# A change to a kernel

A Trainium2 kernel in Tile. Each change is traced through the code before it is run; then its result is given, and at the end why.

## The inputs

From the reference program:

~~~python
D_MODEL = 1024
BATCH = 1
SEQ = 2048
DEPTH = 1
D_MIX = D_MODEL
HEAD_DIM = 64
N_Q_HEADS = 8
N_KV_HEADS = 2
Q_PER_KV = N_Q_HEADS // N_KV_HEADS
D_ATTN = N_Q_HEADS * HEAD_DIM
D_CONV = D_MIX - D_ATTN
CONV_WIDTH = 31
WINDOW = 128
BLOCK = 128
N_BUCKETS = 32
MAX_EXACT = N_BUCKETS // 2
MAX_DISTANCE = 128
D_FF = int(math.ceil(8 * D_MODEL / 3 / 256) * 256)
EPS = 1e-6
D_Q = N_Q_HEADS * HEAD_DIM
D_KV = N_KV_HEADS * HEAD_DIM
D_IN = D_Q + 2 * D_KV + 2 * D_CONV
kernel_name = "hymba_conformer_swa_sink_hybrid"
_drawn_inputs = setup_inputs
def setup_inputs(seed: int = 0) -> dict:
    key = jax.random.key(seed)
    ks = jax.random.split(key, 20)
    f = jnp.float32
    nrm = lambda k, shp, sc: jax.random.normal(k, shp, f) * sc
    gain = lambda k, n: 1.0 + 0.05 * jax.random.normal(k, (n,), f)
    return {
        "x": jax.random.normal(ks[0], (BATCH, SEQ, D_MODEL), f),
        "mix_pre_g": gain(ks[1], D_MODEL),
        "mix_post_g": gain(ks[2], D_MODEL),
        "ffn_pre_g": gain(ks[3], D_MODEL),
        "ffn_post_g": gain(ks[4], D_MODEL),
        "w_in": nrm(ks[5], (D_MODEL, D_IN), D_MODEL ** -0.5),
        "conv_dw": nrm(ks[6], (CONV_WIDTH, D_CONV), CONV_WIDTH ** -0.5),
        "conv_dw_b": nrm(ks[7], (D_CONV,), 0.02),
        "conv_ln_g": gain(ks[8], D_CONV),
        "conv_ln_b": nrm(ks[9], (D_CONV,), 0.02),
        "w_conv_pw": nrm(ks[10], (D_CONV, D_CONV), D_CONV ** -0.5),
        "attn_sinks": nrm(ks[11], (N_Q_HEADS,), 0.5),
        "rel_bias": nrm(ks[12], (N_BUCKETS, N_Q_HEADS), 0.5),
        "w_out": nrm(ks[13], (D_MIX, D_MODEL), D_MIX ** -0.5),
        "w_gate": nrm(ks[14], (D_MODEL, D_FF), D_MODEL ** -0.5),
        "w_up": nrm(ks[15], (D_MODEL, D_FF), D_MODEL ** -0.5),
        "w_down": nrm(ks[16], (D_FF, D_MODEL), D_FF ** -0.5),
    }
def setup_inputs(seed=0):
    import zlib
    import numpy as np
    out = dict(_drawn_inputs(seed))
    spreads = {}
    factors = {'conv_ln_b': 3.676, 'attn_sinks': 8.0}
    for name, (base, spread) in spreads.items():
        noise = np.random.default_rng([zlib.crc32(name.encode()), seed]).standard_normal(out[name].shape)
        drawn = base * np.exp(spread * noise) if base else spread * noise
        out[name] = __import__('jax').numpy.asarray(drawn.astype(out[name].dtype))
    for name, factor in factors.items():
        out[name] = (out[name] * factor).astype(out[name].dtype)
    return out
~~~

## The kernel

This version passes the check below.

~~~python
import math
from contextlib import ExitStack
import numpy as np
import concourse.bacc as bacc
import concourse.bass as bass
import concourse.tile as tile
from concourse import bass_utils, mybir
from concourse._compat import with_exitstack
from concourse.masks import make_identity
F32 = mybir.dt.float32
F32R = mybir.dt.float32r
BF16 = mybir.dt.bfloat16
I32 = mybir.dt.int32
AF = mybir.ActivationFunctionType
ALU = mybir.AluOpType
PSUM = bass.MemoryType.PSUM
DRAM = bass.MemoryType.DRAM
S = 2048
D = 1024
DFF = 2816
P = 128
T = 512
NT = S // T
KC = D // P
NF = DFF // P
TAPS = 31
HALO = TAPS - 1
EPS = 1e-6
NEG = -1e30
W3 = 3 * P
@with_exitstack
def layer_kernel(ctx, tc, x, cols, rows, sinks, relb, onehot, exch, w_in, w_pw, w_out, w_gate, w_up, w_down, out):
    nc = tc.nc
    ctx.enter_context(nc.allow_non_contiguous_dma(reason="broadcast and skewed constant loads"))
    cst = ctx.enter_context(tc.tile_pool(name="cst", bufs=1))
    sb = ctx.enter_context(tc.tile_pool(name="sb", bufs=1))
    ps = ctx.enter_context(tc.tile_pool(name="ps", bufs=1, space=PSUM))
    dr = ctx.enter_context(tc.tile_pool(name="dr", bufs=1, space=DRAM))
    uid = [0]
    def nm(s):
        uid[0] += 1
        return f"{s}_{uid[0]}"
    def f4(shape=(P, D), dt=F32):
        return sb.tile(list(shape), dt, tag="f4", name=nm("f4"), bufs=10)
    def hl():
        return sb.tile([P, 2, T], F32R, tag="hl", name=nm("hl"), bufs=16)
    def mid(shape=(P, 2, T), dt=F32R):
        return sb.tile(list(shape), dt, tag="mid", name=nm("mid"), bufs=8)
    def f2(shape=(P, T), dt=F32):
        return sb.tile(list(shape), dt, tag="f2", name=nm("f2"), bufs=8)
    def sm(n, dt=F32):
        return sb.tile([P, n], dt, tag="sm", name=nm("sm"), bufs=24)
    def bank(tag, bufs):
        return ps.tile([P, T], F32, tag=tag, name=nm(tag), bufs=bufs)
    mm = lambda: bank("mm", 3)
    tr = lambda: bank("tr", 2)
    dn = lambda: bank("dn", 2)
    cv = lambda: bank("cv", 1)
    act = nc.scalar.activation
    stt = nc.vector.scalar_tensor_tensor
    vtt = nc.vector.tensor_tensor
    vts = nc.vector.tensor_scalar
    ptt = nc.gpsimd.tensor_tensor
    mat = nc.tensor.matmul
    def weight(src):
        raw = sb.tile([P, D], F32, tag="raw", name=nm("raw"), bufs=3)
        nc.sync.dma_start(raw, src)
        w = sb.tile([P, 2, D], F32R, tag="w", name=nm("w"), bufs=3)
        act(w[:, 0], raw, AF.Copy)
        ptt(w[:, 1], raw, w[:, 0].bitcast(F32), ALU.subtract)
        return w
    def rsqrt(ssq, n, mean_over):
        v = sm(n)
        y = sm(n)
        t = sm(n)
        vts(v, ssq, 1.0 / mean_over, EPS, ALU.mult, ALU.add)
        vts(y.bitcast(I32), v.bitcast(I32), 1, None, ALU.logical_shift_right)
        vts(y.bitcast(I32), y.bitcast(I32), -1, 0x5F3759DF, ALU.mult, ALU.add)
        for _ in range(3):
            vtt(t, y, y, ALU.mult)
            stt(t, v, -0.5, t, ALU.mult, ALU.mult)
            stt(y, t, 1.5, y, ALU.add, ALU.mult)
        return y
    def three(o, pairs):
        n = 3 * len(pairs)
        i = 0
        for (sh, sl), (mh, ml) in pairs:
            for a, b in ((sh, mh), (sh, ml), (sl, mh)):
                mat(o, a, b, start=i == 0, stop=i == n - 1)
                i += 1
    ident = cst.tile([P, P], F32, name="ident")
    make_identity(nc, ident)
    NCOL = cols.shape[1]
    colt = cst.tile([P, NCOL], F32, name="colt")
    nc.sync.dma_start(colt, cols)
    g_pre = colt[:, 0:8]
    g_ffn = colt[:, 8:16]
    dwb = colt[:, 16:20]
    ln_g = colt[:, 20:24]
    ln_b = colt[:, 24:28]
    dw = colt[:, 28 : 28 + 4 * TAPS].rearrange("p (c j) -> p c j", c=4)
    half = cst.tile([P, 4 * TAPS + 8], F32, name="half")
    dwh = half[:, : 4 * TAPS].rearrange("p (c j) -> p c j", c=4)
    vts(dwh, dw, 0.5, None, ALU.mult)
    lnh = half[:, 4 * TAPS :]
    vts(lnh, colt[:, 20:28], 0.5, None, ALU.mult)
    snk = cst.tile([P, 8], F32, name="snk")
    nc.sync.dma_start(snk, sinks.partition_broadcast(P))
    nsnk = cst.tile([P, 8], F32, name="nsnk")
    vts(nsnk, snk, -1.0, None, ALU.mult)
    mixT = dr.tile([KC, P, S], F32, name="mixT")
    h_scr = dr.tile([S, D], F32, name="h_scr")
    flip = f2((P, P))
    nc.sync.dma_start(flip, exch)
    rel = cst.tile([33, 8], F32, name="rel")
    nc.vector.memset(rel, 1.0)
    nc.sync.dma_start(rel[0:32], relb)
    oh = f2((P, W3))
    nc.sync.dma_start(oh[0:33], onehot)
    pb = tr()
    mat(pb[0:8, 0:W3], rel, oh[0:33], start=True, stop=True)
    bs = f2((P, W3))
    nc.vector.tensor_copy(bs[0:8], pb[0:8, 0:W3])
    b_scr = dr.tile([8, W3], F32, name="b_scr")
    nc.sync.dma_start(b_scr, bs[0:8])
    bias = []
    for g in range(2):
        t = mid((P, 4, 256), F32)
        rev = f4()
        src = b_scr[4 * g : 4 * g + 4]
        nc.sync.dma_start(
            rev.rearrange("p (h k) -> p h k", h=4),
            bass.AP(tensor=src.tensor, offset=src.offset, ap=[[1, P], [W3, 4], [1, 256]]),
        )
        for n in range(2):
            o = tr()
            mat(o, flip, rev[:, n * T : (n + 1) * T], start=True, stop=True)
            nc.vector.tensor_copy(t.rearrange("p h k -> p (h k)")[:, n * T : (n + 1) * T], o)
        bias.append(t)
    kz = []
    for g in range(2):
        o = 64 * (1 - g)
        row = []
        for _ in range(2):
            k = mid((P, T + P), F32R)
            nc.gpsimd.memset(k[o : o + 64].bitcast(F32), 0.0)
            nc.gpsimd.memset(k[64 * g : 64 * g + 64, 0:P].bitcast(F32), 0.0)
            row.append(k)
        kz.append(row)
    vtok = mid((P, 5, P), F32)
    glu = [[None] * 4 for _ in range(NT)]
    def stage_a(t):
        xs = []
        ssq = sm(4)
        for s in range(4):
            xt = f4()
            r0 = t * T + s * P
            nc.sync.dma_start(xt, x[r0 : r0 + P])
            j = f2((P, D), BF16)
            act(j, xt, AF.Square, accum_out=ssq[:, s : s + 1])
            xs.append(xt)
        r = rsqrt(ssq, 4, D)
        for s in range(4):
            act(xs[s], xs[s], AF.Copy, scale=r[:, s : s + 1])
        hn = transpose_split(xs, g_pre)
        def proj(u):
            w = weight(w_in[u]).rearrange("p a (k c) -> p a k c", c=P)
            o = mm()
            three(o, [((w[:, 0, k], w[:, 1, k]), (hn[k][:, 0], hn[k][:, 1])) for k in range(KC)])
            return o
        for c in range(4):
            og = proj(2 * c)
            th = f2()
            act(th, og, AF.Tanh, scale=0.5)
            oa = proj(2 * c + 1)
            g = sb.tile([P, HALO + T], F32, tag="glu", name=nm("glu"), bufs=5)
            if t == 0:
                nc.vector.memset(g[:, 0:HALO], 0.0)
            else:
                nc.vector.tensor_copy(g[:, 0:HALO], glu[t - 1][c][:, T : T + HALO])
            stt(g[:, HALO:], th, 1.0, oa, ALU.add, ALU.mult)
            glu[t][c] = g
        ok = proj(8)
        for g in range(2):
            sl = slice(64 * g, 64 * g + 64)
            kh, kl = kz[g]
            if t:
                act(kh[sl, 0:P], kh[sl, T : T + P].bitcast(F32), AF.Copy)
                act(kl[sl, 0:P], kl[sl, T : T + P].bitcast(F32), AF.Copy)
            act(kh[sl, P:], ok[sl], AF.Copy)
            vtt(kl[sl, P:], ok[sl], kh[sl, P:].bitcast(F32), ALU.subtract)
        ov = proj(9)
        vt = f2()
        act(vt, ov, AF.Copy)
        pv = tr()
        for s in range(4):
            nc.tensor.transpose(pv[:, s * P : (s + 1) * P], vt[:, s * P : (s + 1) * P], ident)
        if t:
            nc.vector.tensor_copy(vtok[:, 0], vtok[:, 4])
        nc.vector.tensor_copy(vtok[:, 1:5].rearrange("p a b -> p (a b)"), pv)
        q = []
        for i in range(4):
            oq = proj(10 + i)
            qi = hl()
            act(qi[:, 0], oq, AF.Copy, scale=0.125)
            stt(qi[:, 1], oq, 0.125, qi[:, 0].bitcast(F32), ALU.mult, ALU.subtract)
            q.append(qi)
        return q
    def transpose_split(xs, g):
        hn = []
        for k in range(KC):
            b = tr()
            for s in range(4):
                nc.tensor.transpose(b[:, s * P : (s + 1) * P], xs[s][:, k * P : (k + 1) * P], ident)
            hk = hl()
            act(hk[:, 0], b, AF.Copy, scale=g[:, k : k + 1])
            stt(hk[:, 1], b, g[:, k : k + 1], hk[:, 0].bitcast(F32), ALU.mult, ALU.subtract)
            hn.append(hk)
        return hn
    def stage_b(t, q):
        for b in range(4):
            first = t == 0 and b == 0
            lo = P if first else 0
            tok = slice(b * P, (b + 1) * P)
            win = slice(b * P, b * P + 256)
            mx = sm(8)
            pr = [f4((P, 4, 256)) for _ in range(2)]
            for i in range(4):
                o = tr().rearrange("p (g k) -> p g k", g=2)
                for g in range(2):
                    kh, kl = kz[g]
                    three(o[:, g], [((q[i][:, 0, tok], q[i][:, 1, tok]), (kh[:, win], kl[:, win]))])
                for g in range(2):
                    nc.vector.tensor_tensor_reduce(
                        out=pr[g][:, i, lo:],
                        in0=o[:, g, lo:],
                        in1=bias[g][:, i, lo:],
                        op0=ALU.add,
                        op1=ALU.max,
                        scale=1.0,
                        scalar=NEG,
                        accum_out=mx[:, 4 * g + i : 4 * g + i + 1],
                    )
            negm = sm(8)
            stt(negm, mx, -1.0, nsnk, ALU.mult, ALU.min)
            es = sm(8)
            vtt(es, negm, snk, ALU.add)
            act(es, es, AF.Exp)
            den = sm(8)
            for g in range(2):
                for i in range(4):
                    h = 4 * g + i
                    act(
                        pr[g][:, i, lo:],
                        pr[g][:, i, lo:],
                        AF.Exp,
                        bias=negm[:, h : h + 1],
                        accum_out=den[:, h : h + 1],
                    )
            vtt(den, den, es, ALU.add)
            rd = sm(8)
            nc.vector.reciprocal(rd, den)
            pt = []
            for g in range(2):
                ptt(
                    pr[g][:, :, lo:],
                    pr[g][:, :, lo:],
                    rd[:, 4 * g : 4 * g + 4].unsqueeze(2).to_broadcast([P, 4, 256 - lo]),
                    ALU.mult,
                )
                pg = f4((P, 2, T))
                for kb in range(1 if first else 0, 2):
                    o = tr()
                    for i in range(4):
                        nc.tensor.transpose(o[:, i * P : (i + 1) * P], pr[g][:, i, kb * P : (kb + 1) * P], ident)
                    act(pg[:, kb], o, AF.Copy)
                pt.append(pg)
            o = dn()
            for kb in range(1 if first else 0, 2):
                for g in range(2):
                    sl = slice(64 * g, 64 * g + 64)
                    mat(o[sl], vtok[:, b + kb, sl], pt[g][:, kb], start=first or kb == 0, stop=kb == 1)
            at = f2()
            act(at, o, AF.Copy)
            c0 = t * T + b * P
            nc.sync.dma_start(
                mixT[0:4, :, c0 : c0 + P].rearrange("c p t -> p c t"), at.rearrange("p (c t) -> p c t", c=4)
            )
    def stage_c(t):
        ys = []
        for c in range(4):
            g = glu[t][c]
            y = cv()
            vts(y, g[:, 0:T], dwh[:, c, 0:1], dwb[:, c : c + 1], ALU.mult, ALU.add)
            for j in range(1, TAPS):
                stt(y, g[:, j : j + T], dwh[:, c, j : j + 1], y, ALU.mult, ALU.add)
            yc = f2()
            act(yc, y, AF.Copy)
            ys.append(yc)
        mv = sm(8).rearrange("p (s a) -> p s a", a=2)
        yt = []
        for s in range(4):
            b = tr()
            for c in range(4):
                nc.tensor.transpose(b[:, c * P : (c + 1) * P], ys[c][:, s * P : (s + 1) * P], ident)
            st = sm(6)
            nc.vector.bn_stats(st, b)
            nc.vector.bn_aggr(mv[:, s], st)
            y = f2()
            act(y, b, AF.Copy)
            yt.append(y)
        r = rsqrt(mv[:, :, 1], 4, 1.0)
        nmr = sm(4)
        stt(nmr, mv[:, :, 0], -1.0, r, ALU.mult, ALU.mult)
        for s in range(4):
            act(yt[s], yt[s], AF.Identity, scale=r[:, s : s + 1], bias=nmr[:, s : s + 1])
        sc = []
        for c in range(4):
            b = tr()
            for s in range(4):
                nc.tensor.transpose(b[:, s * P : (s + 1) * P], yt[s][:, c * P : (c + 1) * P], ident)
            th = f2()
            act(th, b, AF.Tanh, scale=lnh[:, c : c + 1], bias=lnh[:, 4 + c : 5 + c])
            v = f2()
            act(v, b, AF.Identity, scale=ln_g[:, c : c + 1], bias=ln_b[:, c : c + 1])
            stt(v, th, 1.0, v, ALU.add, ALU.mult)
            h = hl()
            act(h[:, 0], v, AF.Copy)
            ptt(h[:, 1], v, h[:, 0].bitcast(F32), ALU.subtract)
            sc.append(h)
        for mp in range(2):
            w = weight(w_pw[mp]).rearrange("p a (m k c) -> p a m k c", m=2, c=P)
            for m in range(2):
                o = mm()
                three(o, [((w[:, 0, m, k], w[:, 1, m, k]), (sc[k][:, 0], sc[k][:, 1])) for k in range(4)])
                z = f2()
                act(z, o, AF.Copy, scale=0.5)
                nc.sync.dma_start(mixT[4 + 2 * mp + m, :, t * T : (t + 1) * T], z)
    def block_matmul(acc, units, ng):
        for s in range(len(acc)):
            for n in range(2):
                o = dn()
                cs = slice(n * T, (n + 1) * T)
                three(o, [((a[s // 4][:, 0, ss(s)], a[s // 4][:, 1, ss(s)]), (w[:, 0, cs], w[:, 1, cs])) for a, w in units])
                if ng == 0:
                    nc.vector.tensor_copy(acc[s][:, cs], o)
                else:
                    vtt(acc[s][:, cs], acc[s][:, cs], o, ALU.add)
    def ss(s):
        return slice((s % 4) * P, (s % 4 + 1) * P)
    def post_scale(acc, g_row):
        n = len(acc)
        ssq = sm(n)
        for s in range(n):
            j = f2((P, D), BF16)
            act(j, acc[s], AF.Square, accum_out=ssq[:, s : s + 1])
        r = rsqrt(ssq, n, D)
        gb = f4()
        nc.sync.dma_start(gb, rows[g_row].partition_broadcast(P))
        for s in range(n):
            stt(acc[s], acc[s], r[:, s : s + 1], gb, ALU.mult, ALU.mult)
    def stage_w(w):
        acc = [f4() for _ in range(4)]
        for gi in range(4):
            units = []
            for c in (2 * gi, 2 * gi + 1):
                m = f2()
                nc.sync.dma_start(m, mixT[c, :, w * T : (w + 1) * T])
                a = hl()
                act(a[:, 0], m, AF.Copy)
                vtt(a[:, 1], m, a[:, 0].bitcast(F32), ALU.subtract)
                units.append(([a], weight(w_out[c])))
            block_matmul(acc, units, gi)
        post_scale(acc, 0)
        ssq = sm(4)
        hs = []
        for s in range(4):
            xt = f4()
            r0 = w * T + s * P
            nc.sync.dma_start(xt, x[r0 : r0 + P])
            ptt(xt, xt, acc[s], ALU.add)
            nc.sync.dma_start(h_scr[r0 : r0 + P], xt)
            j = f2((P, D), BF16)
            act(j, xt, AF.Square, accum_out=ssq[:, s : s + 1])
            hs.append(xt)
        r = rsqrt(ssq, 4, D)
        for s in range(4):
            act(acc[s], hs[s], AF.Copy, scale=r[:, s : s + 1])
        return transpose_split(acc, g_ffn)
    def stage_f(ws, hns):
        nsub = 4 * len(ws)
        acc = [f4() for _ in range(nsub)]
        def gate_up(gi):
            units = []
            for f in (2 * gi, 2 * gi + 1):
                wg = weight(w_gate[f]).rearrange("p a (k c) -> p a k c", c=P)
                wu = weight(w_up[f]).rearrange("p a (k c) -> p a k c", c=P)
                sgs = []
                for hn in hns:
                    o = mm()
                    three(o, [((wg[:, 0, k], wg[:, 1, k]), (hn[k][:, 0], hn[k][:, 1])) for k in range(KC)])
                    sg = f2()
                    act(sg, o, AF.Silu)
                    sgs.append(sg)
                ms = []
                for hn, sg in zip(hns, sgs):
                    o = mm()
                    three(o, [((wu[:, 0, k], wu[:, 1, k]), (hn[k][:, 0], hn[k][:, 1])) for k in range(KC)])
                    vtt(sg, sg, o, ALU.mult)
                    m = mid()
                    act(m[:, 0], sg, AF.Copy)
                    ptt(m[:, 1], sg, m[:, 0].bitcast(F32), ALU.subtract)
                    ms.append(m)
                units.append(ms)
            return units
        NG = NF // 2
        cur = gate_up(0)
        for gi in range(NG):
            nxt = gate_up(gi + 1) if gi + 1 < NG else None
            wd = [weight(w_down[2 * gi + j]) for j in range(2)]
            block_matmul(acc, list(zip(cur, wd)), gi)
            cur = nxt
        for hi, w in enumerate(ws):
            a = acc[4 * hi : 4 * hi + 4]
            post_scale(a, 1)
            for s in range(4):
                ht = f4()
                r0 = w * T + s * P
                nc.sync.dma_start(ht, h_scr[r0 : r0 + P])
                vtt(ht, ht, a[s], ALU.add)
                nc.sync.dma_start(out[r0 : r0 + P], ht)
    q = stage_a(0)
    stage_b(0, q)
    for t in range(1, NT):
        q = stage_a(t)
        stage_b(t, q)
        stage_c(t - 1)
    hn0 = stage_w(0)
    stage_f([0], [hn0])
    stage_c(NT - 1)
    hn1 = stage_w(1)
    hn2 = stage_w(2)
    stage_f([1, 2], [hn1, hn2])
    hn3 = stage_w(3)
    stage_f([3], [hn3])
def _bucket_onehot():
    d = np.arange(P)
    df = np.maximum(d, 1).astype(np.float32)
    large = 16 + (np.log(df / np.float32(16)) / np.float32(math.log(8)) * np.float32(16)).astype(np.int32)
    bucket = np.where(d < 16, d, np.minimum(large, 31))
    oh = np.zeros((33, W3), np.float32)
    oh[32] = NEG
    j = 255 - d
    oh[bucket, j] = 1.0
    oh[32, j] = 0.0
    return oh
def kernel(x, mix_pre_g, mix_post_g, ffn_pre_g, ffn_post_g, w_in, conv_dw, conv_dw_b,
           conv_ln_g, conv_ln_b, w_conv_pw, attn_sinks, rel_bias, w_out,
           w_gate, w_up, w_down):
    f = lambda a: np.asarray(a)
    cc = np.ascontiguousarray
    col = lambda a, n: f(a).reshape(n, P).T
    cols = cc(np.concatenate([
        col(mix_pre_g, 8), col(ffn_pre_g, 8), col(conv_dw_b, 4), col(conv_ln_g, 4), col(conv_ln_b, 4),
        f(conv_dw).reshape(TAPS, 4, P).transpose(2, 1, 0).reshape(P, 4 * TAPS)], axis=1))
    rows = cc(np.stack([f(mix_post_g), f(ffn_post_g)]))
    ar = np.arange(P)
    units = []
    for c in range(4):
        units += [1280 + P * c + ar, 768 + P * c + ar]
    units += [512 + ar, 640 + ar]
    pair = lambda i: np.concatenate([64 * i + np.arange(64), 64 * (4 + i) + np.arange(64)])
    units += [pair(i) for i in range(4)]
    wi = f(w_in)[:, np.concatenate(units)]
    def kblocks(w):
        n = w.shape[1] // P
        return cc(w.reshape(-1, P, n, P).transpose(2, 1, 0, 3).reshape(n, P, -1))
    wo = f(w_out)[np.concatenate([pair(i) for i in range(4)] + [np.arange(512, 1024)])]
    wp = kblocks(f(w_conv_pw)).reshape(2, 2, P, 512).transpose(0, 2, 1, 3).reshape(2, P, D)
    args = [
        ("x", cc(f(x).reshape(S, D))),
        ("cols", cols),
        ("rows", rows),
        ("sinks", cc(f(attn_sinks))),
        ("relb", cc(f(rel_bias))),
        ("onehot", _bucket_onehot()),
        ("exch", cc(np.eye(P, dtype=np.float32)[::-1])),
        ("w_in", kblocks(wi)),
        ("w_pw", cc(wp)),
        ("w_out", cc(wo.reshape(KC, P, D))),
        ("w_gate", kblocks(f(w_gate))),
        ("w_up", kblocks(f(w_up))),
        ("w_down", cc(f(w_down).reshape(NF, P, D))),
    ]
    nc = bacc.Bacc("TRN2", target_bir_lowering=False, num_devices=1)
    aps = [nc.dram_tensor(n, a.shape, F32, kind="ExternalInput").ap() for n, a in args]
    out = nc.dram_tensor("out", (S, D), F32, kind="ExternalOutput").ap()
    with tile.TileContext(nc) as tc:
        layer_kernel(tc, *aps, out)
    nc.finalize()
    res = bass_utils.run_bass_kernel_spmd(nc, [dict(args)], core_ids=[0])
    return res.results[0]["out"].reshape(1, S, D)
~~~

## The check

Each version is built for the chip and then run in the instruction-level simulator with its race detector on. The run must end, and the outputs must be finite and agree with the reference within bounds. A version can fail by a data race, a semaphore race, a deadlock, NaN or inf, wrong values, a read of memory that it has not written, or a refusal by the build. The simulator fills memory that was never written with NaN and refuses most reads of bytes that still belong to an earlier tile. Tile gives a tile its slot at its first write; tiles of one tag take their slots in the order in which the code first writes them, while other ready work may be reordered; a deadlock over slots is found when the kernel is built.

## Change 1, to the kernel above

~~~diff
--- before.py
+++ after.py
@@ -37,9 +37,10 @@
     ps = ctx.enter_context(tc.tile_pool(name="ps", bufs=1, space=PSUM))
     dr = ctx.enter_context(tc.tile_pool(name="dr", bufs=1, space=DRAM))
     uid = [0]
+    lab = ["X0"]
     def nm(s):
         uid[0] += 1
-        return f"{s}_{uid[0]}"
+        return f"{s}@{lab[0]}_{uid[0]}"
     def f4(shape=(P, D), dt=F32):
         return sb.tile(list(shape), dt, tag="f4", name=nm("f4"), bufs=10)
     def hl():
@@ -53,8 +54,7 @@
     def bank(tag, bufs):
         return ps.tile([P, T], F32, tag=tag, name=nm(tag), bufs=bufs)
     mm = lambda: bank("mm", 3)
-    tr = lambda: bank("tr", 2)
-    dn = lambda: bank("dn", 2)
+    tr = lambda: bank("tr", 4)
     cv = lambda: bank("cv", 1)
     act = nc.scalar.activation
     stt = nc.vector.scalar_tensor_tensor
@@ -148,64 +148,9 @@
             row.append(k)
         kz.append(row)
     vtok = mid((P, 5, P), F32)
-    glu = [[None] * 4 for _ in range(NT)]
-    def stage_a(t):
-        xs = []
-        ssq = sm(4)
-        for s in range(4):
-            xt = f4()
-            r0 = t * T + s * P
-            nc.sync.dma_start(xt, x[r0 : r0 + P])
-            j = f2((P, D), BF16)
-            act(j, xt, AF.Square, accum_out=ssq[:, s : s + 1])
-            xs.append(xt)
-        r = rsqrt(ssq, 4, D)
-        for s in range(4):
-            act(xs[s], xs[s], AF.Copy, scale=r[:, s : s + 1])
-        hn = transpose_split(xs, g_pre)
-        def proj(u):
-            w = weight(w_in[u]).rearrange("p a (k c) -> p a k c", c=P)
-            o = mm()
-            three(o, [((w[:, 0, k], w[:, 1, k]), (hn[k][:, 0], hn[k][:, 1])) for k in range(KC)])
-            return o
-        for c in range(4):
-            og = proj(2 * c)
-            th = f2()
-            act(th, og, AF.Tanh, scale=0.5)
-            oa = proj(2 * c + 1)
-            g = sb.tile([P, HALO + T], F32, tag="glu", name=nm("glu"), bufs=5)
-            if t == 0:
-                nc.vector.memset(g[:, 0:HALO], 0.0)
-            else:
-                nc.vector.tensor_copy(g[:, 0:HALO], glu[t - 1][c][:, T : T + HALO])
-            stt(g[:, HALO:], th, 1.0, oa, ALU.add, ALU.mult)
-            glu[t][c] = g
-        ok = proj(8)
-        for g in range(2):
-            sl = slice(64 * g, 64 * g + 64)
-            kh, kl = kz[g]
-            if t:
-                act(kh[sl, 0:P], kh[sl, T : T + P].bitcast(F32), AF.Copy)
-                act(kl[sl, 0:P], kl[sl, T : T + P].bitcast(F32), AF.Copy)
-            act(kh[sl, P:], ok[sl], AF.Copy)
-            vtt(kl[sl, P:], ok[sl], kh[sl, P:].bitcast(F32), ALU.subtract)
-        ov = proj(9)
-        vt = f2()
-        act(vt, ov, AF.Copy)
-        pv = tr()
-        for s in range(4):
-            nc.tensor.transpose(pv[:, s * P : (s + 1) * P], vt[:, s * P : (s + 1) * P], ident)
-        if t:
-            nc.vector.tensor_copy(vtok[:, 0], vtok[:, 4])
-        nc.vector.tensor_copy(vtok[:, 1:5].rearrange("p a b -> p (a b)"), pv)
-        q = []
-        for i in range(4):
-            oq = proj(10 + i)
-            qi = hl()
-            act(qi[:, 0], oq, AF.Copy, scale=0.125)
-            stt(qi[:, 1], oq, 0.125, qi[:, 0].bitcast(F32), ALU.mult, ALU.subtract)
-            q.append(qi)
-        return q
+    glu_scr = dr.tile([4, P, S], F32, name="glu_scr")
+    hn_scr = dr.tile([S, D], F32, name="hn_scr")
+    qs = {}
     def transpose_split(xs, g):
         hn = []
         for k in range(KC):
@@ -217,8 +162,80 @@
             stt(hk[:, 1], b, g[:, k : k + 1], hk[:, 0].bitcast(F32), ALU.mult, ALU.subtract)
             hn.append(hk)
         return hn
-    def stage_b(t, q):
+    def stage_a(t, before_kv):
+        L = f"A{t}"
+        lab[0] = L
+        xs = []
+        ssq = sm(4)
+        for s in range(4):
+            xt = f4()
+            r0 = t * T + s * P
+            nc.sync.dma_start(xt, x[r0 : r0 + P])
+            j = f2((P, D), BF16)
+            act(j, xt, AF.Square, accum_out=ssq[:, s : s + 1])
+            xs.append(xt)
+        r = rsqrt(ssq, 4, D)
+        for s in range(4):
+            act(xs[s], xs[s], AF.Copy, scale=r[:, s : s + 1])
+        hn = transpose_split(xs, g_pre)
+        yield 3.5
+        lab[0] = L
+        def proj(u):
+            w = weight(w_in[u]).rearrange("p a (k c) -> p a k c", c=P)
+            o = mm()
+            three(o, [((w[:, 0, k], w[:, 1, k]), (hn[k][:, 0], hn[k][:, 1])) for k in range(KC)])
+            return o
+        for c in range(4):
+            og = proj(2 * c)
+            th = f2()
+            act(th, og, AF.Tanh, scale=0.5)
+            yield 5.2
+            lab[0] = L
+            oa = proj(2 * c + 1)
+            g = f2()
+            stt(g, th, 1.0, oa, ALU.add, ALU.mult)
+            nc.sync.dma_start(glu_scr[c, :, t * T : (t + 1) * T], g)
+            yield 5.2
+            lab[0] = L
+        before_kv()
+        lab[0] = L
+        ok = proj(8)
+        for g in range(2):
+            sl = slice(64 * g, 64 * g + 64)
+            kh, kl = kz[g]
+            if t:
+                act(kh[sl, 0:P], kh[sl, T : T + P].bitcast(F32), AF.Copy)
+                act(kl[sl, 0:P], kl[sl, T : T + P].bitcast(F32), AF.Copy)
+            act(kh[sl, P:], ok[sl], AF.Copy)
+            vtt(kl[sl, P:], ok[sl], kh[sl, P:].bitcast(F32), ALU.subtract)
+        yield 5.2
+        lab[0] = L
+        ov = proj(9)
+        vt = f2()
+        act(vt, ov, AF.Copy)
+        pv = tr()
+        for s in range(4):
+            nc.tensor.transpose(pv[:, s * P : (s + 1) * P], vt[:, s * P : (s + 1) * P], ident)
+        if t:
+            nc.vector.tensor_copy(vtok[:, 0], vtok[:, 4])
+        nc.vector.tensor_copy(vtok[:, 1:5].rearrange("p a b -> p (a b)"), pv)
+        yield 5.6
+        lab[0] = L
+        q = []
+        for i in range(4):
+            oq = proj(10 + i)
+            qi = hl()
+            act(qi[:, 0], oq, AF.Copy, scale=0.125)
+            stt(qi[:, 1], oq, 0.125, qi[:, 0].bitcast(F32), ALU.mult, ALU.subtract)
+            q.append(qi)
+            yield 5.2
+            lab[0] = L
+        qs[t] = q
+    def stage_b(t):
+        L = f"B{t}"
+        q = qs[t]
         for b in range(4):
+            lab[0] = L
             first = t == 0 and b == 0
             lo = P if first else 0
             tok = slice(b * P, (b + 1) * P)
@@ -241,6 +258,8 @@
                         scalar=NEG,
                         accum_out=mx[:, 4 * g + i : 4 * g + i + 1],
                     )
+                yield 0.65
+                lab[0] = L
             negm = sm(8)
             stt(negm, mx, -1.0, nsnk, ALU.mult, ALU.min)
             es = sm(8)
@@ -260,8 +279,10 @@
             vtt(den, den, es, ALU.add)
             rd = sm(8)
             nc.vector.reciprocal(rd, den)
+            yield 0.65
             pt = []
             for g in range(2):
+                lab[0] = L
                 ptt(
                     pr[g][:, :, lo:],
                     pr[g][:, :, lo:],
@@ -275,7 +296,9 @@
                         nc.tensor.transpose(o[:, i * P : (i + 1) * P], pr[g][:, i, kb * P : (kb + 1) * P], ident)
                     act(pg[:, kb], o, AF.Copy)
                 pt.append(pg)
-            o = dn()
+                yield 0.9
+            lab[0] = L
+            o = tr()
             for kb in range(1 if first else 0, 2):
                 for g in range(2):
                     sl = slice(64 * g, 64 * g + 64)
@@ -286,39 +309,51 @@
             nc.sync.dma_start(
                 mixT[0:4, :, c0 : c0 + P].rearrange("c p t -> p c t"), at.rearrange("p (c t) -> p c t", c=4)
             )
+            yield 1.8
     def stage_c(t):
-        ys = []
+        L = f"C{t}"
+        yt = sb.tile([P, 4, 4 * P], F32, tag="yt", name=f"yt@{L}", bufs=1)
         for c in range(4):
-            g = glu[t][c]
+            lab[0] = L
+            g = sb.tile([P, HALO + T], F32, tag="glu", name=nm("glu"), bufs=2)
+            if t == 0:
+                nc.vector.memset(g[:, 0:HALO], 0.0)
+                nc.sync.dma_start(g[:, HALO:], glu_scr[c, :, 0:T])
+            else:
+                nc.sync.dma_start(g, glu_scr[c, :, t * T - HALO : (t + 1) * T])
             y = cv()
             vts(y, g[:, 0:T], dwh[:, c, 0:1], dwb[:, c : c + 1], ALU.mult, ALU.add)
             for j in range(1, TAPS):
                 stt(y, g[:, j : j + T], dwh[:, c, j : j + 1], y, ALU.mult, ALU.add)
+                yield 0.68
+                lab[0] = L
             yc = f2()
             act(yc, y, AF.Copy)
-            ys.append(yc)
+            yield 0.68
+            lab[0] = L
+            b = tr()
+            for s in range(4):
+                nc.tensor.transpose(b[:, s * P : (s + 1) * P], yc[:, s * P : (s + 1) * P], ident)
+            act(yt[:, :, c * P : (c + 1) * P], b.rearrange("p (s c) -> p s c", c=P), AF.Copy)
+            yield 0.1
+        lab[0] = L
         mv = sm(8).rearrange("p (s a) -> p s a", a=2)
-        yt = []
-        for s in range(4):
-            b = tr()
-            for c in range(4):
-                nc.tensor.transpose(b[:, c * P : (c + 1) * P], ys[c][:, s * P : (s + 1) * P], ident)
+        for s in range(4):
             st = sm(6)
-            nc.vector.bn_stats(st, b)
+            nc.vector.bn_stats(st, yt[:, s])
             nc.vector.bn_aggr(mv[:, s], st)
-            y = f2()
-            act(y, b, AF.Copy)
-            yt.append(y)
         r = rsqrt(mv[:, :, 1], 4, 1.0)
         nmr = sm(4)
         stt(nmr, mv[:, :, 0], -1.0, r, ALU.mult, ALU.mult)
-        for s in range(4):
-            act(yt[s], yt[s], AF.Identity, scale=r[:, s : s + 1], bias=nmr[:, s : s + 1])
+        yield 4
+        lab[0] = L
+        for s in range(4):
+            act(yt[:, s], yt[:, s], AF.Identity, scale=r[:, s : s + 1], bias=nmr[:, s : s + 1])
         sc = []
         for c in range(4):
             b = tr()
             for s in range(4):
-                nc.tensor.transpose(b[:, s * P : (s + 1) * P], yt[s][:, c * P : (c + 1) * P], ident)
+                nc.tensor.transpose(b[:, s * P : (s + 1) * P], yt[:, s, c * P : (c + 1) * P], ident)
             th = f2()
             act(th, b, AF.Tanh, scale=lnh[:, c : c + 1], bias=lnh[:, 4 + c : 5 + c])
             v = f2()
@@ -328,6 +363,8 @@
             act(h[:, 0], v, AF.Copy)
             ptt(h[:, 1], v, h[:, 0].bitcast(F32), ALU.subtract)
             sc.append(h)
+            yield 2
+            lab[0] = L
         for mp in range(2):
             w = weight(w_pw[mp]).rearrange("p a (m k c) -> p a m k c", m=2, c=P)
             for m in range(2):
@@ -336,18 +373,22 @@
                 z = f2()
                 act(z, o, AF.Copy, scale=0.5)
                 nc.sync.dma_start(mixT[4 + 2 * mp + m, :, t * T : (t + 1) * T], z)
-    def block_matmul(acc, units, ng):
+                yield 2
+                lab[0] = L
+    def ss(s):
+        return slice((s % 4) * P, (s % 4 + 1) * P)
+    def block_matmul(acc, units, ng, L):
         for s in range(len(acc)):
             for n in range(2):
-                o = dn()
+                lab[0] = L
+                o = tr()
                 cs = slice(n * T, (n + 1) * T)
                 three(o, [((a[s // 4][:, 0, ss(s)], a[s // 4][:, 1, ss(s)]), (w[:, 0, cs], w[:, 1, cs])) for a, w in units])
                 if ng == 0:
                     nc.vector.tensor_copy(acc[s][:, cs], o)
                 else:
                     vtt(acc[s][:, cs], acc[s][:, cs], o, ALU.add)
-    def ss(s):
-        return slice((s % 4) * P, (s % 4 + 1) * P)
+                yield 1.3
     def post_scale(acc, g_row):
         n = len(acc)
         ssq = sm(n)
@@ -359,18 +400,22 @@
         nc.sync.dma_start(gb, rows[g_row].partition_broadcast(P))
         for s in range(n):
             stt(acc[s], acc[s], r[:, s : s + 1], gb, ALU.mult, ALU.mult)
-    def stage_w(w):
+    def stage_w(w, spill):
+        L = f"W{w}"
+        lab[0] = L
         acc = [f4() for _ in range(4)]
         for gi in range(4):
             units = []
             for c in (2 * gi, 2 * gi + 1):
+                lab[0] = L
                 m = f2()
                 nc.sync.dma_start(m, mixT[c, :, w * T : (w + 1) * T])
                 a = hl()
                 act(a[:, 0], m, AF.Copy)
                 vtt(a[:, 1], m, a[:, 0].bitcast(F32), ALU.subtract)
                 units.append(([a], weight(w_out[c])))
-            block_matmul(acc, units, gi)
+            yield from block_matmul(acc, units, gi, L)
+        lab[0] = L
         post_scale(acc, 0)
         ssq = sm(4)
         hs = []
@@ -378,32 +423,55 @@
             xt = f4()
             r0 = w * T + s * P
             nc.sync.dma_start(xt, x[r0 : r0 + P])
-            ptt(xt, xt, acc[s], ALU.add)
-            nc.sync.dma_start(h_scr[r0 : r0 + P], xt)
+            ptt(acc[s], xt, acc[s], ALU.add)
+            nc.sync.dma_start(h_scr[r0 : r0 + P], acc[s])
             j = f2((P, D), BF16)
-            act(j, xt, AF.Square, accum_out=ssq[:, s : s + 1])
-            hs.append(xt)
+            act(j, acc[s], AF.Square, accum_out=ssq[:, s : s + 1])
         r = rsqrt(ssq, 4, D)
         for s in range(4):
-            act(acc[s], hs[s], AF.Copy, scale=r[:, s : s + 1])
-        return transpose_split(acc, g_ffn)
-    def stage_f(ws, hns):
+            act(acc[s], acc[s], AF.Copy, scale=r[:, s : s + 1])
+            if spill:
+                r0 = w * T + s * P
+                nc.sync.dma_start(hn_scr[r0 : r0 + P], acc[s])
+        yield 0.1
+        hns[w] = acc
+    def load_hn(w):
+        lab[0] = f"W{w}"
+        xs = []
+        for s in range(4):
+            xt = f4()
+            r0 = w * T + s * P
+            nc.sync.dma_start(xt, hn_scr[r0 : r0 + P])
+            xs.append(xt)
+        return xs
+    hns = {}
+    def stage_f(ws, make_hn, finish=None):
+        L = f"F{ws[0]}"
+        lab[0] = L
         nsub = 4 * len(ws)
-        acc = [f4() for _ in range(nsub)]
-        def gate_up(gi):
+        acc = []
+        hn_t = []
+        def gate_up(gi, res):
             units = []
             for f in (2 * gi, 2 * gi + 1):
+                lab[0] = L
                 wg = weight(w_gate[f]).rearrange("p a (k c) -> p a k c", c=P)
                 wu = weight(w_up[f]).rearrange("p a (k c) -> p a k c", c=P)
                 sgs = []
-                for hn in hns:
+                for hi in range(len(ws)):
+                    if len(hn_t) <= hi:
+                        hn_t.append(make_hn[hi]())
+                    lab[0] = L
+                    hn = hn_t[hi]
                     o = mm()
                     three(o, [((wg[:, 0, k], wg[:, 1, k]), (hn[k][:, 0], hn[k][:, 1])) for k in range(KC)])
                     sg = f2()
                     act(sg, o, AF.Silu)
                     sgs.append(sg)
+                    yield 5.2
                 ms = []
-                for hn, sg in zip(hns, sgs):
+                for hn, sg in zip(hn_t, sgs):
+                    lab[0] = L
                     o = mm()
                     three(o, [((wu[:, 0, k], wu[:, 1, k]), (hn[k][:, 0], hn[k][:, 1])) for k in range(KC)])
                     vtt(sg, sg, o, ALU.mult)
@@ -411,16 +479,24 @@
                     act(m[:, 0], sg, AF.Copy)
                     ptt(m[:, 1], sg, m[:, 0].bitcast(F32), ALU.subtract)
                     ms.append(m)
+                    yield 5.2
                 units.append(ms)
-            return units
+            res.append(units)
         NG = NF // 2
-        cur = gate_up(0)
+        res = []
+        yield from gate_up(0, res)
         for gi in range(NG):
-            nxt = gate_up(gi + 1) if gi + 1 < NG else None
+            if gi + 1 < NG:
+                yield from gate_up(gi + 1, res)
+            elif finish:
+                finish()
+            lab[0] = L
             wd = [weight(w_down[2 * gi + j]) for j in range(2)]
-            block_matmul(acc, list(zip(cur, wd)), gi)
-            cur = nxt
+            if gi == 0:
+                acc += [f4() for _ in range(nsub)]
+            yield from block_matmul(acc, list(zip(res[gi], wd)), gi, L)
         for hi, w in enumerate(ws):
+            lab[0] = L
             a = acc[4 * hi : 4 * hi + 4]
             post_scale(a, 1)
             for s in range(4):
@@ -429,20 +505,65 @@
                 nc.sync.dma_start(ht, h_scr[r0 : r0 + P])
                 vtt(ht, ht, a[s], ALU.add)
                 nc.sync.dma_start(out[r0 : r0 + P], ht)
-    q = stage_a(0)
-    stage_b(0, q)
-    for t in range(1, NT):
-        q = stage_a(t)
-        stage_b(t, q)
-        stage_c(t - 1)
-    hn0 = stage_w(0)
-    stage_f([0], [hn0])
-    stage_c(NT - 1)
-    hn1 = stage_w(1)
-    hn2 = stage_w(2)
-    stage_f([1, 2], [hn1, hn2])
-    hn3 = stage_w(3)
-    stage_f([3], [hn3])
+    class Lane:
+        def __init__(self, rate):
+            self.rate = rate
+            self.items = []
+            self.credit = 0.0
+            self.done = set()
+        def add(self, name, gen, needs=None):
+            self.items.append((name, gen, needs))
+        def pump(self, dt):
+            self.credit = min(self.credit + dt * self.rate, 6.0)
+            while self.items and self.credit > 0:
+                name, gen, needs = self.items[0]
+                if needs and not needs():
+                    self.credit = 0.0
+                    return
+                try:
+                    self.credit -= next(gen)
+                except StopIteration:
+                    self.done.add(name)
+                    self.items.pop(0)
+        def until(self, name):
+            while name not in self.done:
+                assert self.items, name
+                n, gen, needs = self.items[0]
+                assert not needs or needs(), n
+                for _ in gen:
+                    pass
+                self.done.add(n)
+                self.items.pop(0)
+    lb = Lane(0.65)
+    lc = Lane(0.55)
+    lw = Lane(0.4)
+    lanes = [lb, lc, lw]
+    def run(gen):
+        for c in gen:
+            for lane in lanes:
+                lane.pump(c)
+    for t in range(NT):
+        run(stage_a(t, (lambda: lb.until(f"B{t-1}")) if t else (lambda: None)))
+        lb.add(f"B{t}", stage_b(t))
+        lc.add(f"C{t}", stage_c(t))
+    lc.until("C0")
+    run(stage_w(0, False))
+    lb.until("B3")
+    for w in range(1, NT):
+        lw.add(f"W{w}", stage_w(w, True), lambda w=w: f"C{w}" in lc.done)
+    lc.rate = 0.6
+    def make(w, loaded):
+        def go():
+            if w not in hns or loaded:
+                lw.until(f"W{w}")
+            return transpose_split(load_hn(w) if loaded else hns[w], g_ffn)
+        return go
+    def fin0():
+        lc.until("C3")
+        lw.until("W3")
+    run(stage_f([0], [make(0, False)], fin0))
+    run(stage_f([1, 2], [make(1, True), make(2, True)]))
+    run(stage_f([3], [make(3, True)]))
 def _bucket_onehot():
     d = np.arange(P)
     df = np.maximum(d, 1).astype(np.float32)
~~~

### Trace

1. The hunks, in the diff's order.
   - `nm` adds a label `lab[0]`, so only tile names change.
   - PSUM: tag `dn` goes and `tr` has 4 buffers. With `mm` 3 and `cv` 1 this makes 8 banks.
   - `stage_a` becomes a generator. The gated product goes through an `f2` tile to the DRAM tile `glu_scr`. `before_kv()` runs ahead of the writes to `kz` and `vtok`.
   - `stage_b` yields, and its value product uses `tr()`.
   - `stage_c` loads `g` (tag `glu`, 2 buffers) from `glu_scr` and gathers into `yt` (8192 bytes a partition). It yields after each tap and between the two `m` of one `w`.
   - `block_matmul` uses `tr()` and yields 1.3 per block.
   - `stage_w` updates `acc` in place and can spill to `hn_scr`; `load_hn` reads that back.
   - `stage_f` makes its `hn` lazily and allocates `acc` at `gi == 0`.
   - `Lane` interleaves B, C and W with the main stage.

2. Space per partition.
   - `f4` 40960, `hl` 65536, `mid` 32768, `f2` 16384, `raw` 12288, `w` 24576 and `sm` 768 add up to 193280 bytes.
   - `glu` is now 2 × 2168 = 4336, `yt` is 8192, and the constants take about 1750. The total is about 207560.
   - The Trainium skill's SBUF page gives about 208 KiB usable, 212992 bytes, so it fits. PSUM fills exactly 8 banks.

3. Are `kz` and `vtok` overwritten while B of the previous tile still has reads to issue? In `stage_a(t)` the call `lb.until(f"B{t-1}")` exhausts that generator before `ok = proj(8)`. Every read by B{t-1} is therefore earlier in the code, and tile dependencies order it. Closed.

4. Are the DRAM scratches written before they are read?
   - C{t} is added after `run(stage_a(t, ...))`. For t=1 it reads columns 482 to 1023 of `glu_scr`, written by A0 and A1. For t=0 the 30 halo columns are memset.
   - W{w} reads `mixT` and needs C{w} done. B{w} is done because `lb.until("B3")` precedes the W items, and W0 follows both B0 and `lc.until("C0")`.
   - `load_hn` follows `lw.until`, and `spill` is True for W1 to W3. No unwritten read is found.

5. Live tiles per tag when the code is run serially.
   - `hl`: hn 8, q 4 and sc 4 make 16 of 16. In F0 it is 8 + 4 + 2. In F12 it is 16 with the lanes empty.
   - `f4`: in F0, `acc` 4, W's `acc` 4 and one `gb` or `xt` make 9. F12's tail is 8 + 1 = 9.
   - `mid`: 7 persistent tiles end with B3, before F0. F12 then uses 8 of 8.
   - `cv`: only the C lane uses it, one tile at a time.
   These hold.

6. Tag `w` has `bufs=3`. Which weights survive a yield?
   - In A each `w` is used up before the yield: 0.
   - C holds 1 between its two `m`.
   - W holds 2 across 8 blocks: `units.append(([a], weight(w_out[c])))`, then `yield from block_matmul(acc, units, gi, L)`.
   - F0's gate/up phase keeps `wu` alone after the gate matmuls. Its block phase keeps `wd`, 2 tiles, across 8 blocks.
   W0 as the main stage with C gives 2 + 1 = 3, which fits. F0's `wd` beside a W group in progress gives 4, one too many.

7. Does W really run beside F0's blocks?
   - C costs about 4 × 21.2 + 4 + 8 + 8 = 105 credits. A stage_a yields about 76.7, so lane C at 0.55 gains about 42 per stage_a.
   - A1 to A3 give about 126: C0 is finished and C1 has about 21. W0 adds about 23.
   - One F0 group is 4 × 5.2 + 8 × 1.3 = 31.2, worth 18.7 at rate 0.6. C1 therefore ends after about three groups, near gi 3 of 11.
   - W1 then starts at rate 0.4. Each F0 group gives it 12.5 credits, about 9.6 blocks out of 32, so W1 spans more than three F0 groups, long before `fin0`.

8. Could the fourth `w` tile simply wait until an older one is freed, with other work passing it? Take `wd` written when W1 is mid-group with 6 blocks left.
   - W holds two slots and wd0 takes the third. The `act` that first writes wd1 waits until W's group ends.
   - In `three`, the first matmuls of an F block use wd0 and write the `tr` tile. The chain then needs wd1, so that bank stays open.
   - After each F block lane W receives 0.52, and a W block costs 1.3, so one W block comes per two or three F blocks. A code order of F1 F2 W F3 F4 W is typical.
   - First writes of `tr` tiles keep code order. F1 and F2 take two banks; W takes a third, ends and frees it. F3 and F4 follow.
   - Four F chains now hold all four banks, each needing wd1. The next W block has no bank, and W's weights are freed only after its remaining blocks.
   - The cycle: wd1 waits for W's weights, W's blocks wait for a `tr` bank, and the banks wait for wd1. No reordering breaks it, because the order within the tag is fixed.

9. Might the phase spare it, with W near its group's end each time `wd` is allocated?
   - With one or two blocks left, W can finish before four F banks fill. W then opens its next group inside the F blocks: one of its weights waits for `wd` and about three W banks stay open, but one bank remains for F, so that group can get through.
   - The phase moves by about 9.6 − 8 = 1.6 blocks per F0 group. After a near-end phase, a later `wd` meets about six blocks left, the case of step 8.
   - W1 covers at least three such points, and W2 can add more. Escaping all of them is not plausible with these rates.

10. Other places, briefly. `bn_stats` now reads SBUF, and the copy into `yt` is a ScalarE read of PSUM, which the PSUM page allows. The `mm` tiles are never held across a yield. `ptt(acc[s], xt, acc[s], ALU.add)` has SBUF operands only. The convolution taps and halo offsets select the same 31 columns as before.

11. Weighing: data order, scratch contents, space and values hold up. The slots of `w` do not: F0's two `wd` beside W1's two `w_out` weights exceed three, and the four shared `tr` banks close the loop. The forecast is a slot deadlock, found when the kernel is built.

Verdict before the run: it deadlocks (chance of passing: 13 in 100).

### Result

The version deadlocked.

~~~text
DeadlockException: Deadlock detected!
Tile cv@C2_1022_6039 (needed by I-6040, InstTensorScalarPtr from kernel.py::325) is waiting for a slot of tag 'cv' of pool 'ps' (bufs=1); all of that tag's slots are held by cv@C2_952_5614.
Tile glu@C2_1150_6866 (needed by I-6867, InstDMACopy from kernel.py::323) is waiting for a slot of tag 'glu' of pool 'sb' (bufs=2); all of that tag's slots are held by glu@C2_1021_6037, glu@C2_1074_6422.
Tile w@F0_981_5763 (needed by I-5764, InstActivation from kernel.py::69) is waiting for a slot of tag 'w' of pool 'sb' (bufs=3); all of that tag's slots are held by w@F0_979_5758, w@W1_960_5628, w@W1_964_5638.
Tile raw@W1_1001_5910 (needed by I-5911, InstDMACopy from kernel.py::67) is waiting for a slot of tag 'raw' of pool 'sb' (bufs=3); all of that tag's slots are held by raw@F0_980_5761, raw@F0_993_5863, raw@F0_995_5868.
Tile tr@W1_987_5811 (needed by I-5812, InstMatmult from kernel.py::89) is waiting for a slot of tag 'tr' of pool 'ps' (bufs=4); all of that tag's slots are held by tr@F0_982_5766, tr@F0_984_5783, tr@F0_985_5792, tr@F0_986_5802.
If the tiles on a line above must be live at the same time, raise bufs= for their tag or give some of them another tag.
  line 619, in kernel: with tile.TileContext(nc) as tc:
~~~

## Trying a fix

Steps 6 and 8 found this. `w@F0_981` waits while `w@F0_979`, `w@W1_960` and `w@W1_964` hold all 3 slots; `tr@F0_982`, 984, 985 and 986 hold the 4 banks that `tr@W1_987` needs. No pair may survive a yield, nor C's single weight, since F0's `wu` does.

~~~diff
--- before.py
+++ after.py
@@ -374,6 +374,6 @@
                 act(z, o, AF.Copy, scale=0.5)
                 nc.sync.dma_start(mixT[4 + 2 * mp + m, :, t * T : (t + 1) * T], z)
-                yield 2
-                lab[0] = L
+            yield 4
+            lab[0] = L
     def ss(s):
         return slice((s % 4) * P, (s % 4 + 1) * P)
@@ -415,5 +415,5 @@
                 vtt(a[:, 1], m, a[:, 0].bitcast(F32), ALU.subtract)
                 units.append(([a], weight(w_out[c])))
-            yield from block_matmul(acc, units, gi, L)
+            yield sum(block_matmul(acc, units, gi, L))
         lab[0] = L
         post_scale(acc, 0)
@@ -495,5 +495,5 @@
             if gi == 0:
                 acc += [f4() for _ in range(nsub)]
-            yield from block_matmul(acc, list(zip(res[gi], wd)), gi, L)
+            yield sum(block_matmul(acc, list(zip(res[gi], wd)), gi, L))
         for hi, w in enumerate(ws):
             lab[0] = L
~~~

Each group now runs whole in code order and yields its summed cost, so only F0's `wu` crosses a yield beside other lanes. The peak of `w` is 1 + 2 = 3 of 3. Serial peaks elsewhere stay within bounds: `hl` 16, `f4` 9, `mid` 8, and no `tr` tile crosses a yield. No space is added. The credit cap of 6.0 merely shifts lane phases. The residual risk is a miscount or a value fault that the deadlock hid. Chance of passing: 88 in 100.

The patched version passed the check.

The run confirms that the patched version builds and agrees with the reference; it was not run on a chip. The patch cures the fault. It gives up the lanes' interleaving inside the `block_matmul` calls of every W group and of F0, and between C's two `m`. The yields between F0's gate and up products stay. In F12 and F3 the lanes are empty, so nothing is given up there. No hunk was tested alone. "No pair may survive a yield" is too wide: in F12 `wg` and `wu` still cross one, with the lanes empty.

## Why change 1 failed

The deciding rule, from the check's text, is that tiles of one tag are first written in the order in which the code writes them. Before the change each stage ran to its end, so the two `w_out` weights of a group and the two `wd` of another were never live together, and their `block_matmul` tiles used `dn`, apart from the transposes in `tr`.

On a chip. The build stops while the instructions are being ordered, so no program exists and nothing reaches a chip.

The trace in hindsight. Steps 6 and 8 decided it, and both hold: the count of four against `bufs=3`, then the loop through the `tr` banks. Step 8's order "F1 F2 W F3 F4 W" was offered as typical; the message lists four F0 banks and a W1 tile numbered after all of them.

Step 9's claim that not every phase escapes rested on estimated rates; the first run settles it for W1, with C2 already running, as step 7 reckoned. That build stopped before the later stages were ordered. The patched version then passed with every `bufs` as the change left it, which agrees with step 5's counts.

To carry over. When a Tile change interleaves formerly serial stages, add up, for each tag, the tiles that every lane keeps across its yields, plus those that the running lane takes before its next yield. Where the sum exceeds `bufs`, check whether the holder, before it can free its tiles, needs a further slot of this tag or of another shared one, such as a PSUM bank, that the waiting lane can hold or comes before in the order.
